# A change to a kernel

A Trainium2 kernel in raw Bass. Each change is traced through the code before it is run; then its result is given, and at the end why.

## The inputs

From the reference program:

~~~python
D_MODEL = 1024
BATCH = 1
SEQ = 512
DEPTH = 1
D_MIX = D_MODEL
D_ATTN = D_MIX // 2
D_LRU = D_MIX - D_ATTN
HEAD_DIM = 64
N_ATTN_HEADS = D_ATTN // HEAD_DIM
N_LRU_BLOCKS = 8
LRU_BLOCK = D_LRU // N_LRU_BLOCKS
CONV_WIDTH = 4
LRU_C = 8.0
Q_BLOCK = 128
N_GROUPS = 4
EXPERTS_PER_GROUP = 4
N_EXPERTS = N_GROUPS * EXPERTS_PER_GROUP
TOP_K_IN_GROUP = 2
D_EXPERT = D_MODEL // 2
LN_EPS = 1e-5
RMS_EPS = 1e-6
NEG_INF = -1e30
DEEPNORM_ALPHA = (2.0 * DEPTH) ** 0.25
DEEPNORM_BETA = (8.0 * DEPTH) ** -0.25
D_IN = 3 * D_ATTN + N_ATTN_HEADS + 2 * D_LRU
_first_inputs = first_inputs
_narrow_inputs = first_inputs
GRID_W = 64
CTX_LEN = 256
NA_HEADS = 8
NA_WIN_R = 8
NA_WIN_C = 16
GQA_HEADS = 8
GQA_KV_HEADS = 2
ROPE_THETA = 10000.0
N_EXPERTS_2 = 32
TOP_K = 4
D_FF = D_MODEL
SWIGLU_LIMIT = 7.0
SWIGLU_ALPHA = 1.702
EXPERT_BLOCK = 128
NORM_EPS = 1e-6
NA_WIDTH = NA_HEADS * HEAD_DIM
GQA_WIDTH = GQA_HEADS * HEAD_DIM
GQA_KV_WIDTH = GQA_KV_HEADS * HEAD_DIM
def setup_inputs(seed=0):
    out = dict(first_inputs(seed))
    for name, value in second_inputs(seed + 1).items():
        if name != "x":
            out[name + "_2"] = value
    return out
def setup_inputs(seed=0):
    import zlib
    import numpy as np
    out = dict(_drawn_inputs(seed))
    spreads = {}
    factors = {'ctx_2': 6.953,
     'c_ctx_2': 2.818,
     'b_mod_2': 8.0,
     'g_pre_mix_2': 8.0,
     'g_post_mix_2': 8.0,
     'g_pre_ffn_2': 8.0,
     'g_post_ffn_2': 28.038,
     'rpb_2': 51.382,
     'g_qnorm_2': 8.0,
     'g_knorm_2': 8.0,
     'b_router_2': 47.466,
     'b_gu_2': 43.319,
     'b_dn_2': 64.0}
    for name, (base, spread) in spreads.items():
        noise = np.random.default_rng([zlib.crc32(name.encode()), seed]).standard_normal(out[name].shape)
        drawn = base * np.exp(spread * noise) if base else spread * noise
        out[name] = __import__('jax').numpy.asarray(drawn.astype(out[name].dtype))
    for name, factor in factors.items():
        out[name] = (out[name] * factor).astype(out[name].dtype)
    return out
~~~

## The kernel

This version passes the check below. Parts that the changes do not touch are left out, as marked.

~~~python
from collections import namedtuple
from contextlib import ExitStack, contextmanager
import concourse.bass as bass
from concourse import mybir
F32 = mybir.dt.float32
F32R = mybir.dt.float32r
I32 = mybir.dt.int32
U32 = mybir.dt.uint32
ALU = mybir.AluOpType
ACT = mybir.ActivationFunctionType
AX = mybir.AxisListType
P = 128
D = 1024
KD = D // P
T = 512
# ... lines 16 to 20 left out
DA = 512
ALPHA = 2.0 ** 0.25
NEG = -1e30
SLOTS = 6
HI_SLOTS = 3
AHEAD = 2
CHUNK = 2048
# ... lines 28 to 38 left out
    for _ in range(times):
        pe.matmul(k.psum[:, bank, :], k.ident[:], k.neg_sel[:, 0:4, :].rearrange("p h n -> p (h n)"), start=True, stop=True)
def chain(eng, sem):
    count = [0]
# ... lines 43 to 49 left out
    before = nc.snapshot_sems()
# ... lines 51 to 61 left out
def stream_sems(nc, ctx, prefix, k, used=None, after=None, offset=0, more_hi=(), slots=SLOTS, split=1):
# ... lines 63 to 66 left out
    s.after, s.offset, s.ahead, s.ahead_landed = after, offset, 0, ()
    s.raw = pieces([k.ring[:, i, :] for i in range(slots)], split)
    s.lo = pieces([k.ring_lo[:, i, :] for i in range(slots)], split)
    s.hi = pieces([k.hi_ring[:, i, :] for i in range(HI_SLOTS)] + list(more_hi), split)
    s.landed = [nc.alloc_semaphore(name=(f"{prefix}_landed{i}")) for i in range(slots * split)]
# ... lines 72 to 74 left out
def load_chunk(sp, k, s, src, c, per=0, j=0):
# ... lines 76 to 91 left out
def landed(eng, s, c, per=0, j=0):
# ... lines 93 to 125 left out
    rows = [("conv_w", a["conv_w"].rearrange("o w (j p) -> (o w j) p", p=P)),
            ("conv_b", a["conv_b"].rearrange("o (j p) -> (o j) p", p=P)),
            ("b_rg", a["b_rg"].rearrange("o (j p) -> (o j) p", p=P)),
            ("b_ig", a["b_ig"].rearrange("o (j p) -> (o j) p", p=P)),
            ("lam", a["lru_lambda"].rearrange("o (j p) -> (o j) p", p=P)),
            ("g_lru", a["g_lru"].rearrange("o (j p) -> (o j) p", p=P)),
# ... lines 132 to 137 left out
    at = 0
# ... lines 139 to 143 left out
    at = COLUMNS[name][0] + j
    return k.cols[:, at:at + n]
NQ = 4
NACC = 4
MOD_PER = 5
class Modulation:
    def __init__(self, nc, name, jobs, acc, pairs, slots, early):
        self.jobs, self.acc, self.pairs, self.slots = jobs, acc, pairs, slots
        self.s = sems(nc, None, name, "acc", "summed", "reduced", "chain", "put", "rows_turned", "rows_made")
        self.landed = [nc.alloc_semaphore(name=f"{name}_landed{i}") for i in range(len(slots))]
        total = KD * len(jobs)
        first = total - 2 * (len(slots) - early)
        first -= first % len(slots)
        self.early, self.until = early, first
        self.place = [c % len(slots) if c < first else early + (c - first) % (len(slots) - early) for c in range(total)]
# ... lines 159 to 162 left out
    def load(self, pool, c):
        slot, n = self.place[c], self.use(c)
        if n:
            pool.wait_ge(self.s.acc, [b for b in range(c) if self.place[b] == slot][-1] + 1)
        _, w, _, piece = self.jobs[c // KD][0:4]
        src = w[0, c % KD * P:(c % KD + 1) * P, piece * D:(piece + 1) * D]
        pool.dma_start(self.slots[slot], src).then_inc(self.landed[slot], 16)
    def accumulate(self, k, dve, u):
        for c in range(u * MOD_PER, min((u + 1) * MOD_PER, len(self.place))):
            i, kd = c // KD, c % KD
            acc, chunk, cond = self.acc[i % NACC], self.slots[self.place[c]], self.jobs[i][0]
# ... lines 174 to 225 left out
def first_in(nc, k, a, xn, u, chunks, whole, ada, acc, later, held):
    rows, nrows = column_rows(a)
    outs = [(n, use, i) for n, ch in enumerate(chunks) for use in ch["uses"]
            for i in range(TT if use["kind"] == "T" else 2)]
    after = [sum(o[0] <= n for o in outs) for n in range(len(chunks))]
    at = k.small
# ... lines 232 to 242 left out
    with stage(nc) as ctx:
# ... lines 244 to 249 left out
        mod = later(nc)
# ... lines 251 to 314 left out
        def _(pe):
            def direct_part(i):
                pe.wait_ge(ada_landed[NQ * i], 16)
                chunk = ada[NQ * i].rearrange("p (k n) -> p k n", k=2)
# ... lines 319 to 419 left out
        def _(dve):
# ... lines 421 to 427 left out
            def accumulate(i, kd):
                c, kk = NQ * i + kd // 2, kd % 2
                chunk = ada[c].rearrange("p (k n) -> p k n", k=2)[:, kk, :]
# ... lines 431 to 501 left out
        s = sems(nc, ctx, name, "rows", "chain", "ready", "root", "done", "stored")
        at = k.small
# ... lines 504 to 575 left out
def log1p_series(dve, link, x, y, y2, acc):
# ... lines 577 to 581 left out
    link(dve.tensor_scalar(acc, y2, terms[8], terms[7], ALU.mult, ALU.add))
    for n in range(6, -1, -1):
        link(dve.tensor_tensor(acc, acc, y2, ALU.mult))
# ... lines 585 to 592 stand in the diff
    with stage(nc) as ctx:
        s = sems(nc, ctx, "lru", "zero_x", "zero_w", "zero_b", "padded", "ones", "triangle", "loaded", "taps", "conv",
# ... lines 595 to 602 stand in the diff
        w_r = k.rows[:, 0, 0:NJ * P].rearrange("p (j n) -> p j n", j=NJ)
        w_i = k.rows[:, 1, 0:NJ * P].rearrange("p (j n) -> p j n", j=NJ)
        e, y, y2, log, turned = (small[:, 32 * i:32 * i + 32] for i in range(5))
        by_tile = lambda t: t.rearrange("p (t h) -> p t h", h=NH)
        padded = small[:, 160:160 + TT * 96].rearrange("p (t m) -> p t m", t=TT)
# ... lines 608 to 615 stand in the diff
        def _(pool):
            pool.memset(xb[:, :, 0:3], 0.0).then_inc(s.zero_x, 1)
            pool.wait_ge(s.zero_x, 1)
# ... lines 619 to 624 left out
            pool.memset(cumulate, 1.0).then_inc(s.ones, 1)
# ... lines 626 to 630 left out
            pool.wait_ge(s.mod_used, 2)
            pool.memset(fixed.parts[64:P].bitcast(F32), 0.0).then_inc(s.fixed, 1)
            for b in range(2):
                rows = slice(HD * (1 - b), HD * (1 - b) + HD)
                pool.wait_ge(s.fixed, b + 1)
                pool.memset(fixed.padded[rows, b, :, :].bitcast(F32), 0.0).then_inc(s.fixed, 1)
        @block.sync
        def _(sp):
# ... lines 639 to 641 left out
            for w, t in (("w_rg", w_r), ("w_ig", w_i)):
                blocks = a[w][0].rearrange("(j b) p n -> b p j n", b=2)
                for half in range(2):
# ... lines 645 to 662 stand in the diff
            link = chain(dve, s.chain)
            def convolve(pair):
                for tap in (2, 1, 0):
                    for j in (2 * pair, 2 * pair + 1):
# ... lines 667 to 670 left out
                        dve.scalar_tensor_tensor(out=xc[:, j, :], in0=xb[:, j, tap:tap + T], scalar=col(k, "conv_w", tap * NJ + j),
                                                 in1=xc[:, j, :], op0=ALU.mult, op1=ALU.add).then_inc(s.conv, 1)
# ... lines 673 to 677 left out
            for j in range(NJ):
                dve.wait_ge(s.gated, 2 * j + 2)
                dve.tensor_tensor(ig[:, j, :], ig[:, j, :], xc[:, j, :], ALU.mult).then_inc(s.inner, 1)
# ... lines 681 to 695 left out
            for j in range(NJ):
                dve.wait_ge(s.r_square, j + 1)
                dve.scalar_tensor_tensor(out=gb[:, j, :], in0=gb[:, j, :], scalar=1.0, in1=xc[:, j, :], op0=ALU.add,
                                         op1=ALU.mult).then_inc(s.variance, 1)
            def recur(j):
                dve.wait_ge(s.root, j + 1)
                link(dve.tensor_tensor(ig[:, j, :], ig[:, j, :], xc[:, j, :], ALU.mult))
                link(dve.tensor_tensor_scan(gb[:, j, :], r[:, j, :], ig[:, j, :], 0.0, ALU.mult, ALU.add))
                dve.scalar_tensor_tensor(out=out[:, j, :], in0=gl[:, j, :], scalar=0.5, in1=gb[:, j, :], op0=ALU.mult,
# ... lines 705 to 729 stand in the diff
                    i = 2 * j + w
                    if i >= 4:
                        pe.wait_ge(s.gated, i - 3)
                    pe.matmul(k.psum[:, i % 4, :], t[:, j, :], xc[:, j, :], start=True, stop=True).then_inc(s.gates, 1)
# ... lines 734 to 740 left out
            for n in range(2):
                modulate(n)
            pe.wait_ge(s.f_loaded, 16)
            pe.wait_ge(s.padded, 1)
            forget(0)
            pe.wait_ge(s.loaded, 64)
# ... lines 747 to 766 stand in the diff
            def sigmoid(i):
                j, (t, b) = i // 2, ((r, "b_rg"), (ig, "b_ig"))[i % 2]
                act.wait_ge(s.gates, i + 1)
                act.activation(t[:, j, :], k.psum[:, i % 4, :], ACT.Sigmoid, bias=col(k, b, j)).then_inc(s.gated, 1)
            act.wait_ge(s.zero_x, 1)
            for j in range(NJ):
                act.activation(xc[:, j, :], xb[:, j, 3:3 + T], ACT.Identity, bias=col(k, "conv_b", j),
                               scale=col(k, "conv_w", 3 * NJ + j)).then_inc(s.taps, 1)
            act.activation(flat(gl), flat(gb), ACT.Square).then_inc(s.square, 1)
# ... lines 776 to 778 left out
            act.activation(flat(gl), flat(gl), ACT.Tanh, scale=0.7978845608028654 * 0.044715).then_inc(s.tanh, 1)
            act.wait_ge(s.multiplied, 1)
            act.wait_ge(s.b_loaded, 16)
            act.activation(z, k.psum[:, 6, :], ACT.Identity, bias=b_f).then_inc(s.biased, 1)
            for j in range(NJ):
                act.wait_ge(s.inner, j + 1)
                act.activation(xc[:, j, :], r[:, j, :], ACT.Tanh, scale=rate[:, j:j + 1]).then_inc(s.tanh_a, 1)
            act.wait_ge(s.absolute, 1)
            act.activation(e, e, ACT.Exp, scale=-1.0).then_inc(s.exp, 1)
            act.wait_ge(s.tanh_a, NJ)
# ... lines 789 to 791 left out
            for j in range(NJ):
                act.wait_ge(s.decayed, j + 1)
                act.activation(gb[:, j, :], r[:, j, :], ACT.Square).then_inc(s.r_square, 1)
            for j in range(NJ):
                act.wait_ge(s.variance, j + 1)
                act.activation(xc[:, j, :], gb[:, j, :], ACT.Sqrt, scale=-1.0).then_inc(s.root, 1)
            act.wait_ge(s.summed, 1)
            act.wait_ge(s.fixed, 1)
            act.activation(fixed.parts[0:NF], summed, ACT.Copy).then_inc(s.part_hi, 1)
            act.activation(fixed.neg, k.neg_sel[:], ACT.Copy)
            act.activation(fixed.ident, k.ident[:], ACT.Copy)
            act.activation(fixed.causal, k.causal[:], ACT.Copy)
            act.wait_ge(s.part_rest, 1)
            act.activation(fixed.parts[32:32 + NH], rest[32:32 + NH], ACT.Copy).then_inc(s.part_hi, 1)
            act.activation(fixed.third[64:64 + NH], rest[64:64 + NH], ACT.Copy).then_inc(s.part_hi, 1)
            act.wait_ge(s.mod_used, KD)
# ... lines 808 to 816 stand in the diff
    STEPS = NU + 6
    hi, lo = turned
# ... lines 819 to 827 left out
    at, m = {}, len(first)
# ... lines 829 to 841 left out
    with stage(nc) as ctx:
        s = sems(nc, ctx, name, "scored", "biased", "max_ready", "exp_done", "inverted", "scaled", "turned", "rounded",
                 "split", "mixed", "out_hi", "out_lo")
        hooks = make(nc, ctx)
# ... lines 846 to 858 left out
        def _(pe):
# ... lines 860 to 882 left out
            def mix(pair, half):
# ... lines 884 to 895 left out
                for n in (range(middle) if half == 0 else range(middle, len(entries))):
                    v_hi, v_lo, slot, e0, e1 = entries[n]
# ... lines 898 to 905 left out
            for u in range(STEPS):
# ... lines 907 to 909 left out
                    turn_probs(u - 2)
                if mixing(u) is not None:
# ... lines 912 to 917 stand in the diff
                act.wait_ge(s.turned, m + 1)
                act.activation(dst, src, ACT.Copy).then_inc(s.rounded, 1)
# ... lines 920 to 953 left out
        def _(dve):
            def rest(m, dst, src, half):
# ... lines 956 to 981 left out
            for u in range(STEPS):
# ... lines 983 to 993 left out
                for i, group in enumerate(spec.late.get(u, ())):
                    m, rows = at["l", u, i], group["rows"]
                    rest(m, group["lo"], k.psum[rows, 4 + m % 2, 0:group["lo"].shape[-1]], group["hi"][rows])
                hooks.dve_step(dve, u, s)
                if spec.splits and leaving(u - 1) is not None:
                    h = leaving(u - 1)
# ... lines 1000 to 1006 stand in the diff
    v_hi, v_lo = values[:, 0], values[:, 1]
    padded = fixed.padded
# ... lines 1009 to 1011 left out
    spec.splits, spec.bias, spec.late = False, None, {}
    def products(h, t):
        n = (t + 1) * P
        cols, last = slice(0, n), slice(n - P, n)
        q_hi, q_lo = padded[:, h % 2, 0, t * P:n], padded[:, h % 2, 1, t * P:n]
# ... lines 1017 to 1020 left out
    def mix(h, pair):
        cols = slice(P * (h // 2), P * (h // 2) + P)
        return [(v_hi[:, b, cols], v_lo[:, b, cols], b, int(b > 2 * pair), 2) for b in range(2 * pair + 2)]
    def out(h):
        rows = slice(HD * (h % 2), HD * (h % 2) + HD)
        return o[rows, h // 2, :], None, rows
# ... lines 1027 to 1035 stand in the diff
        def sync(sp):
            b_mod, g_mix = a["b_mod_2"][0], a["g_pre_mix_2"][0]
            for b in range(4):
                for c in range(2):
# ... lines 1040 to 1046 stand in the diff
                sp.dma_start(bias_rows[32 * b:32 * b + 2, 0:512],
# ... lines 1048 to 1062 stand in the diff
        def pool(pool):
            for i in range(2):
                value_lo(pool, i)
# ... lines 1066 to 1073 stand in the diff
                pool.tensor_scalar(gained, gained, 1.0, None, ALU.add).then_inc(s.row, 1)
            pool.wait_ge(s.gain_loaded, 32)
            for b in (2, 3):
                gained = mod_rows[32 * b:32 * b + 2, 0:512]
                pool.wait_ge(s.row, b + 3)
                pool.tensor_tensor(gained, gained, bias_rows[32 * b:32 * b + 2, 0:512], ALU.mult).then_inc(s.rows_made, 1)
            pool.wait_ge(s.rows_made, 2)
            for h in range(FROM, NH):
                if h % 2 == 0:
                    pool.wait_ge(s.k_lo, h // 2)
                    key_lo(pool, h // 2)
# ... lines 1085 to 1090 stand in the diff
        def q_lo(eng, h):
            eng.wait_ge(s.q_hi, h + 1)
            dst, src = halves(h, 1)
            eng.tensor_tensor(dst, src, halves(h, 0)[0].bitcast(F32), ALU.subtract).then_inc(s.q_lo, 1)
        def key_hi(act, j):
            act.activation(k_hi[:, j, :], kf[:, j, :], ACT.Copy).then_inc(s.k_hi, 1)
        def key_lo(eng, j):
            eng.wait_ge(s.k_hi, j + 1)
            eng.tensor_tensor(k_lo[:, j, :], kf[:, j, :], k_hi[:, j, :].bitcast(F32), ALU.subtract).then_inc(s.k_lo, 1)
# ... lines 1100 to 1108 left out
        def dve_first(dve):
            q_lo(dve, 0)
            key_lo(dve, 0)
# ... lines 1112 to 1117 stand in the diff
                h = u // TT + 1
                if h >= 2:
                    act.wait_ge(main.scored, TT * (h - 1))
                q_hi(act, h)
        def dve_step(dve, u, main):
            if u == 4:
                key_lo(dve, 1)
            if u % TT == 1 and u // TT + 1 < FROM:
                q_lo(dve, u // TT + 1)
        def queries_ready(pe, h):
# ... lines 1128 to 1133 stand in the diff
        return hooks
    attend(nc, k, "fa", spec, probs, turned, make)
def block_one_mixer(nc, k, a):
    w_1, w_2 = a["w_ada"], a["w_mod_2"]
    g_ffn = col(k, "g_ffn", 0, KD)
    mod, gate = k.mod, k.gate_rows
# ... lines 1140 to 1145 left out
    arena = k.arena
# ... lines 1147 to 1150 left out
    def area(first, n, cols, dtype=F32):
        t = (k.arena if dtype is F32 else k.arena_r)[:, first:first + n * cols]
        return t.rearrange("p (a b) -> p a b", a=n)
    xn = area(0, TT, D)
    u = (area(4096, KD, T, F32R), area(8192, KD, T, F32R))
    q, kf, v = area(12288, 4, T), area(14336, 4, T), area(16384, TT, DA)
    xb, gb = area(18432, 4, T + 3), area(20492, 4, T)
# ... lines 1158 to 1167 left out
    chunks = []
    for first, kind, put in ((gate0, "F", lambda h: put_f(xb, 2 * h, 3)), (gate0 + DA, "F", lambda h: put_f(gb, 2 * h)),
                             (0, "F", lambda h: put_f(q, 2 * h, scale=HD ** -0.5)), (DA, "F", lambda h: put_f(kf, 2 * h)),
                             (2 * DA, "T", lambda h: put_t(v, 256 * h))):
        for h in range(2):
            chunks.append(dict(src=column_chunk(w, first + 256 * h), uses=[dict(kind=kind, put=put(h))]))
    ada = [arena[:, 4096 + CHUNK * c:4096 + CHUNK * (c + 1)] for c in range(NQ)] + [k.ring[:, 2 + c, :] for c in range(NQ)]
# ... lines 1175 to 1180 stand in the diff
    fixed.neg = tail[:, 0:NH * P].rearrange("p (h n) -> p h n", h=NH)
    fixed.parts, fixed.third = tail[:, 1024:1024 + T], k.hi_ring[:, 0, 1024:1024 + T]
    fixed.padded = k.ring_lo[:, 4, :].rearrange("p (b s n) -> p b s n", b=2, s=2)
# ... lines 1184 to 1194 stand in the diff
    branches = Parts()
    branches.whole = [x[:, j, :] for x in (o, lru) for j in range(4)]
    branches.gain = [col(k, name, j) for name in ("g_attn", "g_lru") for j in range(4)]
    branches.parts = (lru, o)
    branches.squares = [area(14336, 4, T), k.ring[:, 2, :].rearrange("p (j n) -> p j n", n=T)]
    branches.sums = [branches.squares[1][:, 0, :], branches.squares[0][:, 0, :]]
    branches.columns = (k.mod_turned, k.mod_columns.rearrange("c (j p) -> (c j) p", p=P))
    spare = k.ring[:, 0:2, :].rearrange("p a (b n) -> p (a b) n", n=D)
    u = k.ring[:, 2:4, :].rearrange("p a (b n) -> p (a b) n", n=T)
    rows = [k.rows[:, 0, :]] + [k.ring[:, 4 + i // 2, D * (i % 2):D * (i % 2) + D] for i in range(4)]
# ... lines 1205 to 1218 left out
def project_and_normalise(nc, k, name, first, mixed, weights, tmp, upper, lower, last, rows, routers, xn, u):
    W = sum(ws.shape[1] for ws, _ in routers)
    router, bias = router_weights(k, W), router_bias(k, W)
    at = k.small
# ... lines 1223 to 1226 left out
    hi, lo, raw = weights
    two = lambda t: x_rows(k.psum[:, 2 * (t % 2):2 * (t % 2) + 2, :])
    x_rows = lambda ap: ap.rearrange("p a n -> p (a n)")
    with stage(nc) as ctx:
        s = sems(nc, ctx, name, "rows", "router", "last", "w_hi", "w_lo", "multiplied", "emptied", "chain", "squared1", "inverted1",
# ... lines 1232 to 1235 left out
        def _(sp):
            if first:
                sp.dma_start(k.pair[0:4 * KD, 0, 0:P], first.columns[1]).then_inc(s.columns, 16)
# ... lines 1239 to 1255 left out
        def _(pe):
# ... lines 1257 to 1285 left out
            def multiply(t):
                if first:
                    multiply_branches(t)
                    return
                if t >= 2:
                    pe.wait_ge(s.emptied, t - 1)
                for kk in range(KD):
                    c, j = kk // 2, kk % 2
                    if t == 0 and j == 0 and c >= lower:
                        pe.wait_ge(s.w_lo, c - lower + 1)
                    a = [x[kk][:, t * P:(t + 1) * P] for x in mixed]
                    for half in range(2):
                        b = [x[c][:, j * D + 512 * half:j * D + 512 * half + 512] for x in (hi, lo)]
                        ins = split3(pe, k.psum[:, 2 * (t % 2) + half, :], a, b, kk == 0, kk == KD - 1)
                ins.then_inc(s.multiplied, 1)
# ... lines 1301 to 1518 left out
def route(nc, k, name, experts, top, groups, m):
# ... lines 1520 to 1523 left out
    NI = R.max_items + 1
# ... lines 1525 to 1528 left out
    RANKS, TURNED, LIST, ROW = (4, 5, 6, 7) if biased else (1, None, 3, 2)
    BEYOND = T if biased else top * T
    with stage(nc) as ctx:
# ... lines 1532 to 1536 left out
        at = [0]
# ... lines 1538 to 1549 left out
        before, ones = take(P, rounded=True), take(P, rounded=True)
# ... lines 1551 to 1572 left out
        def _(sp):
# ... lines 1574 to 1585 left out
            raw = pieces([k.ring[:, i, :] for i in range(SLOTS)], m.split)
# ... lines 1587 to 1680 left out
        def _(act):
# ... lines 1682 to 1694 left out
            row = k.psum[:, ROW, 0:NI]
# ... lines 1696 to 1829 left out
    at = FIRST_Y_AT + 3 * D
# ... lines 1831 to 1836 left out
    rows = w[bass.ds(e, 1)].rearrange(m.row_view, p=P)
# ... lines 1838 to 1842 left out
def experts(nc, k, name, m, ending):
    R = k.route
    FK = m.width // P
    SPLIT = m.split
    KPC, KPD = CHUNK // SPLIT // m.width, CHUNK // SPLIT // D
# ... lines 1848 to 1854 left out
    at = [0]
# ... lines 1856 to 1869 left out
        bias_hl, sel_up, _ = expert_bias(k)
# ... lines 1871 to 1880 left out
    with stage(nc) as ctx:
# ... lines 1882 to 1886 left out
        then = ending(nc, s.finished, ss.chunk_used, FIRST)
# ... lines 1888 to 1953 left out
        def _(pe):
# ... lines 1955 to 1971 left out
            def up(p, half, c0, per, j, before=None):
                for i in range(KD // KPC):
# ... lines 1974 to 1982 left out
                    for kk in range(KPC):
                        kd = KPC * i + kk
# ... lines 1985 to 2035 left out
        def _(act):
            n = act.value_load(R.last[0:1, 0:1], min_val=0, max_val=R.max_items - 1) + 1
            def read_x(j, p, free=True):
# ... lines 2039 to 2041 left out
                part, banks = turned_banks(x_hi[p], KD)
                act.activation(part, banks, ACT.Copy).then_inc(s.x_hi, 1)
                if WHOLE:
                    part, banks = turned_banks(xw[p], KD)
# ... lines 2046 to 2056 left out
            def read_h(j):
                act.wait_ge(s.h_turned, j + 1)
                part, banks = turned_banks(h_hi, FK)
# ... lines 2060 to 2100 left out
        def _(dve):
# ... lines 2102 to 2105 left out
            def lo_x(j, p):
# ... lines 2107 to 2109 left out
                part, banks = turned_banks(x_lo[p], KD)
                dve.tensor_tensor(part, banks, turned_banks(x_hi[p], KD)[0].bitcast(F32), ALU.subtract).then_inc(s.x_lo, 1)
            def lo_h(j):
                dve.wait_ge(s.h_hi, j + 1)
                part, banks = turned_banks(h_lo, FK)
# ... lines 2115 to 2194 left out
    at = k.small
# ... lines 2196 to 2207 left out
        for i, (_, kind) in enumerate(con.chunks):
# ... lines 2209 to 2229 left out
        for i, (src, _) in enumerate(con.chunks):
# ... lines 2231 to 2332 left out
    then = Parts()
    then.sync, then.tensor, then.scalar, then.vector = sync, tensor, scalar, vector
# ... lines 2335 to 2394 left out
    then = Parts()
    then.sync, then.tensor, then.scalar, then.vector = sync, lambda pe: None, scalar, vector
# ... lines 2397 to 2400 left out
    c.rows = k.arena[:, 16384:16384 + TC * D].rearrange("p (t d) -> p t d", t=TC)
# ... lines 2402 to 2410 left out
    c.chunks, c.outs = [], []
# ... lines 2412 to 2451 left out
    at = k.ring[:, 4:6, :].rearrange("p a n -> p (a n)")
# ... lines 2453 to 2456 left out
    rows = flat.rearrange("p (m c) -> p m c", c=48)
# ... lines 2458 to 2462 left out
    half = NH * GRID_H // 2
# ... lines 2464 to 2498 left out
def second_in(nc, k, a, xn, u, chunks, qb, kb, tables, ahead):
    outs = []
    for n, ch in enumerate(chunks):
        ch["width"] = 256
        for use in ch["uses"]:
            count = use["tokens"] // P if use["kind"] == "T" else 2
            outs += [(n, use, i) for i in range(count)]
    after = [sum(o[0] <= n for o in outs) for n in range(len(chunks))]
# ... lines 2507 to 2684 left out
def neighbour_attention(nc, k, a, qa, ka, va, oat):
# ... lines 2686 to 2698 left out
    spec.late = {}
    def products(h, t):
        q_hi, q_lo = padded[:, h % 2, 0, t * P:(t + 1) * P], padded[:, h % 2, 1, t * P:(t + 1) * P]
# ... lines 2702 to 2705 left out
        for at, c0, c1 in pieces:
# ... lines 2707 to 2718 left out
        for slot, b in enumerate((TT, TT + 1, *held[pair])):
# ... lines 2720 to 2723 left out
        rows = slice(HD * (h % 2), HD * (h % 2) + HD)
        return oat[0][rows, h // 2, :], oat[1][rows, h // 2, :], rows
    spec.products, spec.bias, spec.mix, spec.out = products, bias, mix, out
    def make(nc, ctx):
        s = sems(nc, ctx, "nap", "zeroed", "k_hi", "k_lo", "v_hi", "v_lo", "q_hi", "q_lo")
        hooks = Parts()
# ... lines 2730 to 2754 left out
        def q_lo(eng, h):
            eng.wait_ge(s.q_hi, h + 1)
            dst, src = halves(h, 1)
            eng.tensor_tensor(dst, src, halves(h, 0)[0].bitcast(F32), ALU.subtract).then_inc(s.q_lo, 1)
# ... lines 2759 to 2790 left out
        def queries_ready(pe, h):
            if h == 0:
                pe.wait_ge(s.zeroed, 2)
            if h % 2 == 0:
# ... lines 2795 to 2800 stand in the diff
    attend(nc, k, "na", spec, probs, turned, make)
def grouped_attention(nc, k, a, qr, kr, kvb, obt):
# ... lines 2803 to 2814 left out
        dst, rows = queries[:, h % 2, :], slice(HD, P)
# ... lines 2816 to 2828 left out
        rows = slice(HD * (h % 2), HD * (h % 2) + HD)
# ... lines 2830 to 2838 left out
    spec.late = {TT * h - 3: [asked(h)] for h in range(1, NH)}
    spec.late[6], spec.late[10] = keys(1)[0:1], keys(1)[1:2]
    first = [*keys(0), asked(0)]
    def make(nc, ctx):
        s = sems(nc, ctx, "gqp", "v_hi", "v_lo")
        hooks = Parts()
# ... lines 2845 to 2847 left out
        def pool(pool):
            for w in range(2):
# ... lines 2850 to 2855 stand in the diff
        hooks.values_ready = lambda pe: pe.wait_ge(s.v_lo, 2)
        return hooks
# ... lines 2858 to 2860 left out
def merge(nc, k, branches, gate_b, fourth, zt, following):
    gates = (k.ring[:, 4:6, :].rearrange("p a (k n) -> p (a k) n", n=T), gate_b)
    hi = [k.hi_ring[:, i, :] for i in range(HI_SLOTS)] + [fourth]
    raw, lo = [k.ring[:, i, :] for i in range(4)], [k.ring_lo[:, i, :] for i in range(4)]
    with stage(nc) as ctx:
        s = sems(nc, ctx, "mg", "gate_b", "w_hi", "w_lo", "multiplied", "emptied", "second", "z", "z_hi", "next_hi")
        next_landed = [nc.alloc_semaphore(name=f"mg_next{i}") for i in range(3)]
        block = ctx.enter_context(nc.Block())
        @block.sync
        def _(sp):
            sp.dma_start(gate_b, k.branch_gates[1].rearrange("(k p) n -> p k n", p=P)).then_inc(s.gate_b, 16)
            for c in range(3):
                sp.wait_ge(s.multiplied, 4 * c + 4)
                sp.dma_start(raw[c].rearrange("p (a b) -> p a b", a=2), following[c]).then_inc(next_landed[c], 16)
            sp.wait_ge(next_landed[2], 16)
        @block.tensor
        def _(pe):
            for c in range(4):
                pe.wait_ge(s.w_lo, c + 1)
                w = [x[c].rearrange("p (k n) -> p k n", n=512) for x in (hi, lo)]
                for i in range(4):
# ... lines 2882 to 2887 left out
                    ins.then_inc(s.multiplied, 1)
        @block.scalar
        def _(act):
# ... lines 2891 to 2894 left out
            def next_hi(c):
                act.wait_ge(s.multiplied, 4 * c + 4)
                act.wait_ge(next_landed[c], 16)
                act.activation(hi[c], raw[c], ACT.Copy).then_inc(s.next_hi, 1)
            for c in range(4):
                act.activation(hi[c], raw[c], ACT.Copy).then_inc(s.w_hi, 1)
# ... lines 2901 to 2951 left out
def block_two_mixer(nc, k, a):
    def area(first, n, cols, dtype=F32):
        t = (k.arena if dtype is F32 else k.arena_r)[:, first:first + n * cols]
        return t.rearrange("p (a b) -> p a b", a=n)
# ... lines 2956 to 2978 left out
    chunks = [(first_qb + 256 * h, [use_t(qb, 0, 256 * h, u, T)]) for h in range(2)]
# ... lines 2980 to 3004 left out
    following = [row_chunk(a["w_o_2"][0], c) for c in range(4)]
    merge(nc, k, (oat, obt), area(0, KD, T), fourth, zt, following[0:3])
    rows = [k.arena[:, 20480 + D * i:20480 + D * (i + 1)] for i in range(4)]
# ... lines 3008 to 3022 left out
def program(nc, a, out):
    with ExitStack() as ctx:
        def sb(name, shape, dtype=F32):
            return ctx.enter_context(nc.sbuf_tensor("sb_" + name, shape, dtype))
# ... lines 3027 to 3030 left out
        k.ring, k.ring_lo = sb_twice("ring", [P, SLOTS, CHUNK])
        k.hi_plain, k.hi_ring = sb_twice("hi_ring", [P, HI_SLOTS, CHUNK])
        k.x = sb("x", [P, TT, D])
        k.ident, k.ones, k.before, k.causal = (sb(n, [P, P]) for n in ("ident", "ones", "before", "causal"))
        k.neg_sel = sb("neg_sel", [P, NH, P])
        k.iota, k.token, k.half_row = sb("iota", [P, P]), sb("token", [P, TT]), sb("half_row", [64, 1])
        k.rows = sb("rows", [P, 2, D])
        k.pair = sb("pair", [P, 2, 512])
        k.small = sb("small", [P, 128])
        k.cols = sb("cols", [P, column_rows(a)[1]])
        k.bias_cols = sb("bias_cols", [P, 2 * NBIAS])
        k.silu = sb("silu", [P, 3 * KD])
        names = ("sh1_2", "sc1_2", "shc", "scc", "sh1", "sc1", "gt1", "sh2", "sc2", "gt2", "sc2_2", "gt2_2")
        mods = sb("mods", [P, len(names), KD])
        k.mod = {n: mods[:, i, :] for i, n in enumerate(names)}
        k.mod_late = mods[:, 6:12, :].rearrange("p a k -> p (a k)")
        k.mod_turned = mods[:, 0:4, :].rearrange("p a k -> p (a k)")
        k.arena, k.arena_r = sb_twice("arena", [P, ARENA])
        k.psum = ctx.enter_context(nc.psum_tensor("psum_all", [P, 8, 512], F32))
# ... lines 3050 to 3061 left out
        k.gate_rows = nc.dram_tensor("gate_rows", (8, D), F32).ap()
# ... lines 3063 to 3088 left out
~~~

## The check

Each version is built for the chip and then run in the instruction-level simulator with its race detector on. The run must end, and the outputs must be finite and agree with the reference within bounds. A version can fail by a data race, a semaphore race, a deadlock, NaN or inf, wrong values, a read of memory that it has not written, or a refusal by the build. The simulator fills memory that was never written with NaN and refuses most reads of bytes that still belong to an earlier tile.

## Change 1, to the kernel above

~~~diff
--- before.py
+++ after.py
@@ -585,8 +585,30 @@
         link(dve.tensor_scalar(acc, acc, terms[n], None, ALU.add))
     link(dve.tensor_tensor(acc, acc, y, ALU.mult))
 NF = 72
-MOD_SLOTS = 4
-def gates_and_lru(nc, k, a, u, z, rest, small, cumulate, xb, gb, xc, r, ig, gl, out, fixed, mod_rows, mod):
+MOD_SLOTS, MOD_HERE = 4, 13
+class LaterModulation:
+    def __init__(self, nc, k, places):
+        self.chunks = [(c, kd) for c in range(2) for kd in range(KD)]
+        self.banks = (4, 1)
+        self.landed = [nc.alloc_semaphore(name=f"lru_mod_landed{i}") for i in range(MOD_SLOTS)]
+        self.late_landed = [nc.alloc_semaphore(name=f"lru_mod_late{i}") for i in range(len(places))]
+        self.ring, self.places = k.ring, places
+    def chunk(self, n):
+        if n >= MOD_HERE:
+            return self.places[n - MOD_HERE], self.late_landed[n - MOD_HERE], 16
+        if n >= 2:
+            return self.ring[:, (n - 2) % MOD_SLOTS, :], self.landed[(n - 2) % MOD_SLOTS], 16 * ((n - 2) // MOD_SLOTS + 1)
+        return self.ring[:, SLOTS - 2 + n, :], None, 0
+    def multiply(self, pe, k, n):
+        c, kd = self.chunks[n]
+        chunk, landed, count = self.chunk(n)
+        if count:
+            pe.wait_ge(landed, count)
+        for b in range(CHUNK // 512):
+            ins = pe.matmul(k.psum[32 * b:32 * b + 2, self.banks[c], :], k.silu[:, KD + kd:KD + kd + KD + 1:KD],
+                            chunk[:, 512 * b:512 * b + 512], start=kd == 0, stop=kd == KD - 1)
+        return ins
+def gates_and_lru(nc, k, a, u, z, rest, small, cumulate, xb, gb, xc, r, ig, gl, out, fixed, mod_rows, mod, second):
     NJ = DA // P
     HW = HD
     GROUPS = 4
@@ -595,8 +617,6 @@
                  "gates", "gated", "square", "cubic", "inner", "tanh", "gelu", "tanh_a", "decayed", "r_square", "variance",
                  "root", "chain", "f_loaded", "b_loaded", "multiplied", "biased", "turned", "absolute", "exp", "logged", "fixed",
                  "summed", "part_hi", "part_rest", "mod_used")
-        mod_landed = [nc.alloc_semaphore(name=f"lru_mod_landed{i}") for i in range(MOD_SLOTS)]
-        mod_chunks = [(c, kd) for c in range(2) for kd in range(KD)]
         w_f = k.hi_plain[:, 0, 0:KD * 32].rearrange("p (k m) -> p k m", m=32)
         b_f = k.small[:, 100:101]
         rate = k.small[:, 24:24 + NJ]
@@ -608,8 +628,6 @@
         summed = k.psum[0:NF, 6, :]
         flat = lambda t: t.rearrange("p j n -> p (j n)")
         block = ctx.enter_context(nc.Block())
-        def slot(n):
-            return SLOTS - 2 + n if n < 2 else (n - 2) % MOD_SLOTS
         def convolved(j):
             return 6 * (j // 2) + 5 + j % 2
         @block.gpsimd
@@ -645,18 +663,20 @@
                     at_rows = slice(half * HW, (half + 1) * HW)
                     sp.dma_start(t[at_rows, :, at_rows], blocks[half]).then_inc(s.loaded, 16)
             def load_mod(n):
-                c, kd = mod_chunks[n]
-                if n >= 2 + MOD_SLOTS:
+                c, kd = second.chunks[n]
+                chunk, landed, _ = second.chunk(n)
+                if n == MOD_HERE:
+                    sp.wait_ge(s.multiplied, 1)
+                elif 2 + MOD_SLOTS <= n < MOD_HERE:
                     sp.wait_ge(s.mod_used, n - MOD_SLOTS + 1)
-                sp.dma_start(k.ring[:, slot(n), :], a["w_mod_2"][0, kd * P:(kd + 1) * P, c * CHUNK:(c + 1) * CHUNK]
-                             ).then_inc(mod_landed[slot(n)], 16)
+                sp.dma_start(chunk, a["w_mod_2"][0, kd * P:(kd + 1) * P, c * CHUNK:(c + 1) * CHUNK]).then_inc(landed, 16)
             load_mod(2)
             sp.wait_ge(s.zero_b, 1)
             sp.dma_start(b_f[0:NH], a["b_f"].rearrange("o h -> h o")).then_inc(s.b_loaded, 16)
             for n in range(3, 2 + MOD_SLOTS):
                 load_mod(n)
             mod.store_rows(k, sp)
-            for n in range(2 + MOD_SLOTS, len(mod_chunks)):
+            for n in range(2 + MOD_SLOTS, len(second.chunks)):
                 load_mod(n)
         @block.vector
         def _(dve):
@@ -705,25 +725,16 @@
                                          op1=ALU.mult)
             recur(0)
             recur(1)
-            recur(2)
             dve.wait_ge(s.part_hi, 1)
             dve.tensor_tensor(rest, summed, fixed.parts[0:NF].bitcast(F32), ALU.subtract).then_inc(s.part_rest, 1)
-            recur(3)
+            recur(2)
             dve.wait_ge(s.part_hi, 3)
             dve.tensor_tensor(fixed.parts[64:64 + NH], rest[64:64 + NH], fixed.third[64:64 + NH].bitcast(F32), ALU.subtract)
-            dve.wait_ge(s.mod_used, len(mod_chunks))
-            for b in (2, 3):
-                dve.tensor_copy(mod_rows[32 * b:32 * b + 2, 512:1024], k.psum[32 * b:32 * b + 2, 5, :])
+            recur(3)
         @block.tensor
         def _(pe):
             def modulate(n):
-                c, kd = mod_chunks[n]
-                if n >= 2:
-                    pe.wait_ge(mod_landed[slot(n)], 16 * ((n - 2) // MOD_SLOTS + 1))
-                for b in range(CHUNK // 512):
-                    ins = pe.matmul(k.psum[32 * b:32 * b + 2, 4 + c, :], k.silu[:, KD + kd:KD + kd + KD + 1:KD],
-                                    k.ring[:, slot(n), 512 * b:512 * b + 512], start=kd == 0, stop=kd == KD - 1)
-                ins.then_inc(s.mod_used, 1)
+                second.multiply(pe, k, n).then_inc(s.mod_used, 1)
             def gate(j):
                 pe.wait_ge(s.conv, convolved(j))
                 for w, t in enumerate((w_r, w_i)):
@@ -747,20 +758,24 @@
             pe.wait_ge(s.zero_w, 4)
             for j in range(NJ):
                 gate(j)
+            modulate(2)
+            modulate(3)
             forget(1).then_inc(s.multiplied, 1)
             pe.wait_ge(s.biased, 1)
             for t in range(TT):
                 ins = pe.transpose(k.psum[:, 7, t * P:(t + 1) * P], z[:, t * P:(t + 1) * P], k.ident[:])
             ins.then_inc(s.turned, 1)
-            for n in range(2, KD + 1):
+            for n in range(4, KD):
                 modulate(n)
+            pe.wait_ge(s.gated, 2 * NJ)
+            modulate(KD)
             pe.wait_ge(s.logged, 3)
             pe.wait_ge(s.triangle, 1)
             for t in range(TT):
                 ins = pe.matmul(k.psum[0:NF, 6, t * P:], padded[:, t, 0:NF], cumulate[:, 0:T - t * P], start=t == 0,
                                 stop=t == TT - 1)
             ins.then_inc(s.summed, 1)
-            for n in range(KD + 1, len(mod_chunks)):
+            for n in range(KD + 1, MOD_HERE):
                 modulate(n)
         @block.scalar
         def _(act):
@@ -808,9 +823,6 @@
             act.wait_ge(s.conv, 6 * NJ // 2)
             for b in range(CHUNK // 512):
                 act.activation(mod_rows[32 * b:32 * b + 2, 0:512], k.psum[32 * b:32 * b + 2, 4, :], ACT.Copy)
-            act.wait_ge(s.mod_used, len(mod_chunks))
-            for b in (0, 1):
-                act.activation(mod_rows[32 * b:32 * b + 2, 512:1024], k.psum[32 * b:32 * b + 2, 5, :], ACT.Copy)
 def attend(nc, k, name, spec, probs, turned, make, first=(), ahead=()):
     HEADS, TILES = NH, TT
     NU = HEADS * TILES
@@ -912,6 +924,7 @@
                     mix(*mixing(u))
                 for i, group in enumerate(spec.late.get(u, ())):
                     fill(at["l", u, i], group["src"])
+                hooks.pe_step(pe, u)
         @block.scalar
         def _(act):
             def rounded(m, dst, src):
@@ -1000,7 +1013,7 @@
                     out_hi, out_lo, rows = spec.out(h)
                     dve.wait_ge(s.out_hi, h + 1)
                     dve.tensor_tensor(out_lo, k.psum[rows, 6 + h % 2, :], out_hi.bitcast(F32), ALU.subtract).then_inc(s.out_lo, 1)
-def forgetting_attention(nc, k, a, q, kf, v, o, fixed, mod_rows, bias_rows, following, raw):
+def forgetting_attention(nc, k, a, q, kf, v, o, fixed, mod_rows, bias_rows, following, raw, second):
     keys = k.ring_lo[:, 0:2, :].rearrange("p a n -> p (a n)").rearrange("p (s j n) -> p s j n", s=2, j=4)
     k_hi, k_lo = keys[:, 0], keys[:, 1]
     values = k.ring_lo[:, 2:4, :].rearrange("p a n -> p (a n)").rearrange("p (s b n) -> p s b n", s=2, b=TT)
@@ -1027,9 +1040,10 @@
     spec.products, spec.mix, spec.out = products, mix, out
     def make(nc, ctx):
         s = sems(nc, ctx, "fap", "k_hi", "k_lo", "v_hi", "v_lo", "q_hi", "q_lo", "rows_loaded", "gain_loaded", "row",
-                 "rows_made", "rows_stored", "w_landed")
+                 "rows_made", "rows_stored", "w_landed", "mod_used", "mod_out", "late_row")
         hooks = Parts()
         FROM = 4
+        LATE, OUT_AT = len(second.chunks) - MOD_HERE, 11
         def halves(h, which):
             rows = slice(HD * (h % 2), HD * (h % 2) + HD)
             return padded[rows, h % 2, which, :], q[rows, h // 2, :]
@@ -1040,7 +1054,9 @@
                     first = CHUNK * c + 512 * b
                     sp.dma_start(bias_rows[32 * b:32 * b + 2, 512 * c:512 * c + 512],
                                  b_mod[first:first + 512].partition_broadcast(2)).then_inc(s.rows_loaded, 16)
-            for c in range(4):
+            for c in (3, 0, 1, 2):
+                if c < LATE:
+                    sp.wait_ge(s.mod_used, c + 1)
                 sp.dma_start(raw[c].rearrange("p (a b) -> p a b", a=2), following[c]).then_inc(s.w_landed, 16)
             sp.wait_ge(s.row, 4)
             for b in (2, 3):
@@ -1048,15 +1064,17 @@
                              g_mix[512 * b - D:512 * b - D + 512].partition_broadcast(2)).then_inc(s.gain_loaded, 16)
             sp.wait_ge(s.rows_made, 2)
             for b in range(4):
-                row, half = (2, 2, 6, 6)[b], slice(512 * (b % 2), 512 * (b % 2) + 512)
                 sp.dma_start(k.mod_columns[:, 512 * b:512 * b + 512], mod_rows[32 * b:32 * b + 2, 0:512]).then_inc(s.rows_stored, 16)
-                sp.dma_start(k.gate_rows[row:row + 1, half], mod_rows[32 * b:32 * b + 1, 512:D]).then_inc(s.rows_stored, 16)
             rows = k.rpb_rows.rearrange("(r i) (h g c) -> h r i g c", i=16, h=NH, c=48)
             for h in range(NH):
                 for turned_row in range(GRID_H):
                     first = RPB_PAD + (h * RPB_R + turned_row) * RPB_C - 16
                     src = bass.AP(k.rpb_pad.tensor, first, [[1, 16], [RPB_C, GRID_H], [1, 48]])
                     sp.dma_start(rows[h, turned_row], src).then_inc(k.rpb_rows_made, 16)
+            for b in range(4):
+                row, half = (2, 2, 6, 6)[b], slice(512 * (b % 2), 512 * (b % 2) + 512)
+                sp.wait_ge(s.late_row, b + 1)
+                sp.dma_start(k.gate_rows[row:row + 1, half], mod_rows[32 * b:32 * b + 1, 512:D]).then_inc(s.rows_stored, 16)
             sp.wait_ge(s.rows_stored, 128)
             sp.wait_ge(s.w_landed, 64)
             sp.wait_ge(k.mod_stored, 16 * k.mod_stores)
@@ -1066,8 +1084,8 @@
             pool.wait_ge(s.v_lo, 2)
             pool.wait_ge(s.rows_loaded, 128)
             for b in range(4):
-                rows = slice(32 * b, 32 * b + 2)
-                pool.tensor_tensor(mod_rows[rows], mod_rows[rows], bias_rows[rows], ALU.add).then_inc(s.row, 1)
+                early = mod_rows[32 * b:32 * b + 2, 0:512]
+                pool.tensor_tensor(early, early, bias_rows[32 * b:32 * b + 2, 0:512], ALU.add).then_inc(s.row, 1)
             for b in (2, 3):
                 gained = mod_rows[32 * b:32 * b + 2, 0:512]
                 pool.wait_ge(s.row, b + 1)
@@ -1085,6 +1103,12 @@
                     pool.wait_ge(s.k_lo, h // 2 + 1)
                 pool.wait_ge(s.q_lo, h)
                 q_lo(pool, h)
+                b = h - FROM
+                late = mod_rows[32 * b:32 * b + 2, 512:D]
+                pool.wait_ge(s.mod_out, b + 1)
+                pool.wait_ge(s.q_lo, h + 1)
+                pool.tensor_tensor(late, late, bias_rows[32 * b:32 * b + 2, 512:D], ALU.add).then_inc(s.late_row, 1)
+                pool.wait_ge(s.late_row, b + 1)
         def q_hi(act, h):
             dst, src = halves(h, 0)
             act.activation(dst, src, ACT.Copy).then_inc(s.q_hi, 1)
@@ -1112,6 +1136,11 @@
         def act_step(act, u, main):
             if u < 2:
                 value_hi(act, u)
+            if OUT_AT <= u < OUT_AT + 4:
+                b = u - OUT_AT
+                act.wait_ge(s.mod_used, LATE)
+                act.activation(mod_rows[32 * b:32 * b + 2, 512:D], k.psum[32 * b:32 * b + 2, second.banks[1], :],
+                               ACT.Copy).then_inc(s.mod_out, 1)
             if u % 8 == 4 and u < 24:
                 key_hi(act, u // 8 + 1)
             if u % TT == 1 and u < 28:
@@ -1128,6 +1157,10 @@
             if h % 2 == 0:
                 pe.wait_ge(s.k_lo, h // 2 + 1)
             pe.wait_ge(s.q_lo, h + 1)
+        def pe_step(pe, u):
+            if 2 <= u < 2 + LATE:
+                second.multiply(pe, k, MOD_HERE + u - 2).then_inc(s.mod_used, 1)
+        hooks.pe_step = pe_step
         hooks.sync, hooks.pool, hooks.act, hooks.dve = sync, pool, act_first, dve_first
         hooks.act_step, hooks.dve_step, hooks.queries_ready = act_step, dve_step, queries_ready
         hooks.values_ready = lambda pe: pe.wait_ge(s.v_lo, 2)
@@ -1175,6 +1208,7 @@
     columns = first_in(nc, k, a, xn, u, chunks, [arena[:, c:c + T] for c in (22540, 24084)], ada, [k.rows[:, i, :] for i in range(2)],
              beside_in, 8)
     lru, o = area(8192, 4, T), area(2048, 4, T)
+    second = LaterModulation(nc, k, [arena[:, c:c + CHUNK] for c in (4096, 6144, 10240)])
     mod_rows, bias_rows = k.arena[0:98, 18432:18432 + D], k.arena[0:98, 20492:20492 + D]
     tail = k.ring_lo[:, 5, :]
     fixed = Parts()
@@ -1184,11 +1218,11 @@
     fixed.ident, fixed.causal = tail[:, 1792:1792 + P], tail[:, 1920:1920 + P]
     spare = [k.hi_plain[:, i, :].rearrange("p (j n) -> p j n", j=4) for i in (1, 2)]
     gates_and_lru(nc, k, a, u, k.pair[:, 0, :], k.pair[0:NF, 1, :], arena[:, 23060:23060 + 640], arena[:, 22540:22540 + T], xb, gb,
-                  area(0, 4, T), area(2048, 4, T), *spare, lru, fixed, mod_rows, columns)
+                  area(0, 4, T), area(2048, 4, T), *spare, lru, fixed, mod_rows, columns, second)
     following = [row_chunk(a["w_out"][0], c) for c in range(4)]
     upper = [k.arena_r[:, c:c + CHUNK] for c in (22540, 16384, 20492, 18432)]
     raw, lower = ([t[:, c:c + CHUNK] for c in (4096, 6144, 10240, 0)] for t in (k.arena, k.arena_r))
-    forgetting_attention(nc, k, a, q, kf, v, o, fixed, mod_rows, bias_rows, following, raw)
+    forgetting_attention(nc, k, a, q, kf, v, o, fixed, mod_rows, bias_rows, following, raw, second)
     halves = [k.hi_ring[:, i, :].rearrange("p (j n) -> p j n", n=T) for i in range(3)] + [area(12288, 4, T, F32R)]
     o_hi, o_lo, lru_hi, lru_lo = halves
     mixed = [[x[:, j, :] for x in (b1, b2) for j in range(4)] for b1, b2 in ((o_hi, lru_hi), (o_lo, lru_lo))]
@@ -2795,6 +2829,7 @@
                 pe.wait_ge(s.k_lo, h // 2 + 1)
             pe.wait_ge(s.q_lo, h + 1)
         hooks.sync, hooks.pool, hooks.act, hooks.dve = None, pool, act_first, dve_first
+        hooks.pe_step = lambda pe, u: None
         hooks.act_step, hooks.dve_step, hooks.queries_ready = act_step, dve_step, queries_ready
         hooks.values_ready = lambda pe: pe.wait_ge(s.v_lo, 3)
         return hooks
@@ -2850,6 +2885,7 @@
                 pool.wait_ge(s.v_hi, w + 1)
                 pool.tensor_tensor(v_lo[:, :, :, w], v, v_hi[:, :, :, w].bitcast(F32), ALU.subtract).then_inc(s.v_lo, 1)
         hooks.sync, hooks.pool = None, pool
+        hooks.pe_step = lambda pe, u: None
         hooks.act = hooks.dve = lambda eng: None
         hooks.act_step, hooks.dve_step = act_step, lambda dve, u, main: None
         hooks.queries_ready = lambda pe, h: None
~~~

### Trace

1. The hunks in order.
 - `LaterModulation`: 16 chunks (c, kd), PSUM banks `(4, 1)`, 4 ring semaphores, 3 late semaphores.
 - Lru setup: the local slot and semaphore code goes.
 - Sync: chunks 13 to 15 go to `places`.
 - Vector: `recur(2)` and `recur(3)` move later, and the bank 5 copies go.
 - Tensor: `modulate` is reordered and ends at 12.
 - Scalar: the bank 5 copies go.
 - `attend`: `hooks.pe_step`.
 - Forgetting attention: semaphores `mod_used`, `mod_out`, `late_row`; the order of `raw` loads; stores of `gate_rows`; Pool halves; ScalarE copies from bank 1; `pe_step`.
 - Mixer: `places` at arena 4096, 6144, 10240.
 - The two other attentions: an empty `pe_step`.

2. Ring counts. Chunk n in 2..12 uses slot (n-2)%4 and waits for 16*((n-2)//4+1). n=2: slot 0, 16. n=6: slot 0, 32. n=12: slot 2, 48; slot 2 receives 4, 8 and 12, so three increments of 16 make 48. The load of n waits `mod_used` at n-3: n=6 waits for 3, after chunk 2; n=12 waits for 9, after chunk 8, its slot's last user. PE issues 0, 1, 2, 3, 4..7, 8, 9..12 in that order, and the Trainium skill (TensorE) states that matmuls complete in program order. Chunks 0 and 1 return `None, 0` and wait nowhere; the old code waited only for `n >= 2` too, and their load lies outside the printed lines.

3. Could the earlier `modulate(2)` and `modulate(3)` deadlock? Their loads stand before `mod.store_rows(k, sp)`: `load_mod(2)` first, then one wait on `zero_b`, then 3 to 5. The `zero_b` wait is met by the Pool's early memsets. `forget(1)` then releases `multiplied`, ScalarE biases, and PE turns. Chunks 6 and 7 come after `store_rows`, as before. Loads 6.. need `mod_used` of 3 or more, all from already issued matmuls. No cycle appears.

4. Does chunk 13 overwrite live data? `u` covers 4096..8192 and 8192..12288; the places are 4096..6144, 6144..8192 and 10240..12288. In this stage `u` feeds `forget`, whose last matmul increments `multiplied`, and `if n == MOD_HERE: sp.wait_ge(s.multiplied, 1)` precedes 13, 14 and 15 on the same queue. `lru` at 8192..10240 lies between the places, `xc` is 0..2048, `r` 2048..4096, `cumulate` 22540 and `small` 23060. Disjoint. Closed by that wait.

5. Bank 1 in the lru stage: gates i=1 and i=5 use `i % 4` = 1. `modulate(KD)` is n=8, c=1, kd=0, with `start`. Before it stands `pe.wait_ge(s.gated, 2 * NJ)`, so all eight sigmoids have read. The four b outputs lie on partitions 0, 32, 64 and 96, separate quadrants, so by the Trainium skill on PSUM each `start` clears only its own quadrant in that bank. Chunks 9 to 15 accumulate. Z and sums are in bank 6, turning in 7, c=0 in 4. The final ScalarE copies read bank 4 after `mod_used` 8, and no later matmul writes bank 4 in this stage.

6. Vector order: the subtraction into `rest` needs `part_hi` 1, which ScalarE gives after `summed` and `fixed`, with all four `root` increments already issued. `recur(2)` needs only `root` 3. ScalarE waits for `part_rest`, which now precedes `recur(2)`. Does `recur` collide with `rest` or `parts`? It touches `ig`, `xc`, `gb`, `r`, `gl` and `out`; none is `k.pair` or ring slot 5. The removed `mod_used` 16 waits leave with both their copies, so no waiter is left asking for 16.

7. Crossing the stage: bank 1 holds a partial sum of n=8..12. Chunks 13 to 15 may still be in flight, yet their semaphores belong to `second`, made outside both stages. In attention, `second.multiply` at u=2, 3, 4 takes n=13, 14, 15, and each waits `late_landed` at 16. kd runs 5, 6, 7 and `stop` falls on the last.

8. Does attention use bank 1 otherwise? Visible uses are `4 + m % 2` and `6 + h % 2`; the score banks are in left-out lines, as is any call of the helper at line 39 that overwrites a bank. For this attention a score row has at most n = (t+1)*128 = 512 columns, one bank. Whether those lie on 0 and 2, leaving 1 and 3, is not printed. No printed line puts anything else on bank 1.

9. `raw` loads: order 3, 0, 1, 2. c=3 goes to arena 0, the dead `xc`, with no wait. c=0 waits `mod_used` 1 (n=13, at 4096), c=1 waits 2 (6144), c=2 waits 3 (10240). Each destination equals the place just multiplied. `w_landed` still totals 64.
 Does this delay make a cycle? PE reaches u=4 with head 0 and 1 queries, which come from VectorE and ScalarE, and with values from the Pool, which needs only `v_hi` and, afterwards, `rows_loaded`; those loads are issued before the first `mod_used` wait. Gain loads follow u=4, and the Pool's query work starts at head 4. No cycle.

10. Ring reuse: `k_hi` writes `ring_lo` 0:2 and values 2:4. Both `ring` and `ring_lo` come from `sb_twice`, so they may be one memory. Chunks up to 12 were consumed in the former stage; the late chunks live in the arena. Closed.

11. Rows: the early Pool add covers `0:512` only, written by ScalarE in the lru stage. Columns `512:D` are first written by `act_step` at u=11..14 (b=0..3) after `mod_used` 3. The Pool takes b = h-4 for h=4..7, waits `mod_out` b+1, then reads `bias_rows` `512:D`, loaded by the c=1 copies under `rows_loaded` 128. Gain loads overwrite only `0:512`. Nothing unwritten is read.
 Timing: head 4's `q_hi` is at u=13, `key_hi(2)` at u=12, `mod_out` 1 at u=11. Heads 5, 6 and 7 come at 17, 21 and 25, after `mod_out` 4. PE never waits on `late_row`, and the Pool's own wait is met by its own add.

12. Counts: `row` still gets four increments, then two; waits b+1, b+3 and 4 fit. `rows_stored`: four column stores and four gate stores, 8*16 = 128. The gate store for b waits `late_row` b+1; the Pool waits each `late_row` before the next add, so its count is ordered. ScalarE reads PSUM, while the Pool touches SBUF only.

13. Hooks: `pe_step` is set in all three visible `make` functions. The PE block calls it after `hooks = make(nc, ctx)`. Seven semaphores live on outside the stages and three are added to the attention stage; the total cannot be formed.

14. Weighing: every printed access closes. The riskiest is the bank 1 sum that lives into the attention. Its entry closes at `pe.wait_ge(s.gated, 2 * NJ)` and its exit at `act.wait_ge(s.mod_used, LATE)`; the unseen score banks remain the doubt. The forecast is a pass.

Verdict before the run: it passes the check (chance of passing: 81 in 100).

### Result

The version passed the check. It also gave the right result on a Trainium2 chip.

## Why change 1 passed

A near version failed with a data race:

~~~text
RaceCondition: Serialization hazard (Pool instruction with Q7 core 0 reading SBUF partitions 32-47 then Pool instruction with Q7 core 2 reading SBUF partitions 32-47): the earlier instruction is Pool instruction #96 and engine Pool is only synchronized with Pool instructions through #95 when the current instruction issues; two Q7 cores both reading, or both writing, the same 16 SBUF partitions at the same time can corrupt data and hang the Pool engine (seen on trn2 hardware). Make the Pool engine wait for the earlier instruction's completion before it issues the current one.
Earlier instruction:
[cut]
~~~

From that version to this one:

~~~diff
--- before.py
+++ after.py
@@ -1107,5 +1107,7 @@
                 late = mod_rows[32 * b:32 * b + 2, 512:D]
                 pool.wait_ge(s.mod_out, b + 1)
+                pool.wait_ge(s.q_lo, h + 1)
                 pool.tensor_tensor(late, late, bias_rows[32 * b:32 * b + 2, 512:D], ALU.add).then_inc(s.late_row, 1)
+                pool.wait_ge(s.late_row, b + 1)
         def q_hi(act, h):
             dst, src = halves(h, 0)
~~~

The change could most easily have broken at the added Pool `tensor_tensor` on `late`, because its operand starts at partition 32*b. The message, in which core 0 reads partitions 32-47, gives the rule: cores count from the operand's start, and two cores must not read the same 16 partitions unordered.

At h=5, b=1, `late` starts at 32, so core 0 reads 32-47. At h=6, `key_lo(pool, 3)` starts at partition 0, so core 2 reads 32-47. Its `k_lo` and `k_hi` waits name other semaphores, not `late_row`. The message's core 0 then core 2 fits this pair. As printed, the message names no source lines, so the later instruction is likely `key_lo(pool, 3)`. `pool.wait_ge(s.late_row, b + 1)` now closes it.

The other line, `pool.wait_ge(s.q_lo, h + 1)`, covers the reverse order. At h=7, `q_lo` starts at 64, so core 2 reads 96-111; `late` with b=3 starts at 96, so core 0 reads the same block (not run without that line alone). The Pool's program order does not hold the cores together, as the Trainium skill's GPSIMD page says.

The trace in hindsight. The forecast was right, but the trace never tested the Q7 hazard that the near version hit. Steps 11 and 12 touch the deciding wait only for deadlock ("the Pool's own wait is met by its own add") and for counting ("so its count is ordered").

Step 14 says "every printed access closes": the `late` add against the neighbouring `key_lo` and `q_lo` was never examined; it closes by the two added waits. The recounted numbers hold: 48 for slot 2, 128 for `rows_stored`, u=13, 17, 21, 25 for `q_hi` of heads 4 to 7.

Step 8 rested on left-out lines for the score banks; step 10 holds whether or not `sb_twice` shares memory. Step 10 also gives `ring_lo` 0:2 to `k_hi` alone; the printed split puts `k_hi` in slot 0 and `k_lo` in slot 1, which does not change its conclusion. The pass settles the bank 1 doubt for this run.

To carry over. When a Pool instruction on a partition slice is added between Pool instructions with other start partitions, count the Q7 cores from each start and check for a completion wait on both sides wherever different cores share 16 partitions.
